# A change to a kernel

A Trainium2 kernel in raw Bass. Each change is traced through the code before it is run; then its result is given, and at the end why.

## The inputs

From the reference program:

~~~python
D_MODEL = 1024
BATCH = 1
SEQ = 512
DEPTH = 2
D_MIX = D_MODEL
DN_HEADS = 4
DN_DK = 128
DN_DV = 128
DN_CONV = 4
DN_CHUNK = 64
DN_WIDTH = DN_HEADS * DN_DV
DN_KEY_WIDTH = DN_HEADS * DN_DK
GLA_HEADS = 4
GLA_DK = 64
GLA_DV = 128
GLA_GATE_RANK = 16
GLA_TAU = 16.0
GLA_CHUNK = 16
GLA_WIDTH = GLA_HEADS * GLA_DV
GLA_KEY_WIDTH = GLA_HEADS * GLA_DK
IN_SIZES = (DN_KEY_WIDTH, DN_KEY_WIDTH, DN_WIDTH,
            DN_WIDTH,
            DN_HEADS, DN_HEADS,
            GLA_KEY_WIDTH, GLA_KEY_WIDTH, GLA_WIDTH,
            GLA_WIDTH,
            GLA_GATE_RANK)
D_IN_PROJ = 3 * 512 + 512 + 4 + 4 + 256 + 256 + 512 + 512 + 16
DEEPNORM_ALPHA = (2.0 * DEPTH) ** 0.25
DEEPNORM_BETA = (8.0 * DEPTH) ** -0.25
NORM_EPS = 1e-6
N_MIXERS = 3
BLOCK = 128
EPS = 1e-6
NEG = -1e30
SB_HEADS = 16
SB_HEAD_DIM = 64
DIL_GROUPS = ((128, 1), (512, 4), (2048, 16))
DIL_HEADS = 8
DIL_HEAD_DIM = 64
N_BUCKETS = 32
BUCKET_MAX_DIST = 2048
MLA_HEADS = 16
MLA_Q_RANK = 384
def setup_inputs(seed=0):
    out = dict(first_inputs(seed))
    for name, value in second_inputs(seed + 1).items():
        if name != "x":
            out[name + "_2"] = value
    return out
def setup_inputs(seed=0):
    import zlib
    import numpy as np
    out = dict(_drawn_inputs(seed))
    spreads = {}
    factors = {'gla_gate_b': 3.691, 'dn_norm_g': 7.785, 'gla_norm_g': 8.0}
    for name, (base, spread) in spreads.items():
        noise = np.random.default_rng([zlib.crc32(name.encode()), seed]).standard_normal(out[name].shape)
        drawn = base * np.exp(spread * noise) if base else spread * noise
        out[name] = __import__('jax').numpy.asarray(drawn.astype(out[name].dtype))
    for name, factor in factors.items():
        out[name] = (out[name] * factor).astype(out[name].dtype)
    return out
~~~

## The kernel

This version passes the check below. Parts that the changes do not touch are left out, as marked.

~~~python
import math
from collections import Counter, namedtuple
from contextlib import ExitStack, contextmanager
import numpy as np
import concourse.bass as bass
from concourse import mybir
F32 = mybir.dt.float32
F32R = mybir.dt.float32r
I32 = mybir.dt.int32
ALU = mybir.AluOpType
ACT = mybir.ActivationFunctionType
AX_X = mybir.AxisListType.X
P = 128
T = 512
D = 1024
KD = D // P
# ... lines 17 to 20 left out
HEADS = 4
QKV = 12
GLA_SCALE = 64 ** -0.5
GLA_TAU = 16.0
ALPHA = (2.0 * LAYERS) ** 0.25
PROJ_CHUNKS = 14
OUT_CHUNKS = 4
HYBRID_CHUNKS = PROJ_CHUNKS + OUT_CHUNKS
# ... lines 29 to 41 left out
KF = FF // P
# ... lines 43 to 50 left out
C_TAP, C_GB, C_DNG, C_GLG, C_LNG, C_LNB, C_ALOG, C_DTB, C_SMALL = np.cumsum(
    [0, 4 * QKV, 2, 1, 1, KD, KD, HEADS, HEADS]).tolist()
# ... lines 53 to 56 left out
C_GAIN, C_FTAP, C_FBIAS = np.cumsum([0, 2 * 4 * KD, 2 * 3 * 2 * KF]).tolist()
# ... lines 58 to 69 left out
def level_mask(s):
    j, i = np.meshgrid(np.arange(P), np.arange(P), indexing="ij")
    return ((j // (2 * s) == i // (2 * s)) & (i % (2 * s) >= s) & (j % (2 * s) < s)).astype(np.float32)
def level_mask_of(table, n, copies=1):
    return table[:, H_LEVEL + 2 * P * n:H_LEVEL + 2 * P * n + copies * P]
def constants():
    c = np.zeros((P, N_SHARED + N_HYBRID), np.float32)
    j, i = np.meshgrid(np.arange(P), np.arange(P), indexing="ij")
    c[:, K_IDENT:K_IDENT + P] = i == j
    c[:, K_ONES:K_ONES + P] = 1
    c[:, K_NEGTRI:K_NEGTRI + P] = -(j >= i).astype(np.float32)
# ... lines 81 to 88 left out
    for n, s in enumerate(LEVELS):
        level_mask_of(h, n, 2)[:] = np.tile(level_mask(s), 2)
    h[:, H_RESET:H_RESET + T] = np.arange(T) % P != 0
# ... lines 92 to 126 left out
def groups(eng, first, end, total, body):
# ... lines 128 to 134 left out
    elif end > first:
# ... lines 136 to 141 left out
class Stream:
# ... lines 143 to 152 left out
    def load(self, sp, s, between=None):
        def body(i):
            for u in range(2):
# ... lines 156 to 158 left out
                elif c - 1 > 0 and self.ready == 0:
# ... lines 160 to 177 left out
    def high(self, act, s, c, u):
        act.wait_ge(self.landed[u], 8 * (c - u) + 16)
        if not (static(c) and c < 2):
            act.wait_ge(s.made, self.pieces * (c - 1))
        act.copy(self.whi[:, u, 0:self.cols], self.raw[:, u, 0:self.cols]).then_inc(s.high, 1)
# ... lines 183 to 187 left out
    def low(self, dve, s, c, u):
        dve.wait_ge(s.high, c + 1 - self.ready)
        dve.tensor_tensor(self.wlo[:, u, 0:self.cols], self.raw[:, u, 0:self.cols],
                          self.whi[:, u, 0:self.cols].bitcast(F32), ALU.subtract).then_inc(s.split, 1)
# ... lines 192 to 194 left out
    def next_high(self, act, s):
        act.wait_ge(self.next_landed[0], 16)
        act.wait_ge(s.made, self.pieces * (self.chunks - 1))
# ... lines 198 to 231 left out
    def products(self, pe, s, i, ps, freed=None, per_tile=1):
        for u in range(2):
            pe.wait_ge(s.split, 2 * i + u + 1)
            for n in range(2):
# ... lines 236 to 239 left out
                self.feature_tile(pe, out, u, KD * n, KD, 0, True, True,
                                  s.in_lo if static(i) and tile == 0 else None).then_inc(s.made, 1)
    def token_products(self, pe, s, i, ps, tokens=None):
        for u in range(2):
            pe.wait_ge(s.split, 2 * i + u + 1)
            for t in range(TT):
# ... lines 246 to 248 left out
                if u == 1:
                    mm.then_inc(s.made, 1)
GEMM = ("split", "in_hi", "in_lo", "high", "made", "freed")
# ... lines 252 to 258 left out
def hybrid_projections(nc, k, layer, h, gla):
    ps, par, con, x = k.ps, h.par, k.con, k.x
    ident, ones, eps = con[:, K_IDENT:K_IDENT + P], con[:, K_ONES:K_ONES + P], con[:, K_EPS:K_EPS + 1]
    reset = k.hcon[:, H_RESET:H_RESET + T]
# ... lines 263 to 269 stand in the diff
            "turned", "turned_read", "square", "square_sum", "inv_ln", "inv_norm", "normed", "z_silu", "gate_act", "gate_dve",
            "g_ready", "gcol_sum", "gcol", "left_over", "scaled_x", "new_x", landed=k.landed) as s:
        y = stack.enter_context(sbuf(nc, "conv", [P, 4, T], F32))
        sq = stack.enter_context(sbuf(nc, "squares", [P, 4, T], F32))
# ... lines 274 to 279 left out
        st = Stream(k, k.w_stream, layer * HYBRID_CHUNKS, PROJ_CHUNKS, CHUNK, 2, KD, x,
                    None, 1 if layer else 0)
        fall, qs, ks = [h.qkv[:, 4 * n:4 * n + 4].rearrange("p (s f) i -> p s f i", s=2) for n in range(3)]
        kend = h.qkv[:, 2:4]
        lx = gla.k_end[:].rearrange("p t f d -> p (t f d)").rearrange("p (f i) -> p f i", f=2)
        la = gla.q_sum[:]
        bsum = lx
        q, kk = h.gqk[:, 0:2], h.gqk[:, 2:4]
        cq = [v.rearrange("p f (t i) -> p (f t) i", i=P) for v in (bsum, kend)]
        def lower(v, n):
            return v.rearrange("p h (b i) -> p (h b) i", i=2 * LEVELS[n])[:, :, 0:LEVELS[n]]
        def upper(v, n):
# ... lines 292 to 299 stand in the diff
                sp.dma_start(k.x_parked, x[:]).then_inc(s.parked, 16)
            @block.sync
            def _(sp):
                if layer == 0:
# ... lines 304 to 309 left out
            def _(pe):
                def pair(j):
                    n, t = j // TT, j % TT
                    if n:
                        pe.wait_ge(s.scaled, 2 * n)
                    else:
                        pe.wait_ge(s.freed, TT)
                    if j >= 2:
                        pe.wait_ge(s.taken, j - 1)
                    else:
                        pe.wait_ge(s.act_step, 2)
                        pe.wait_ge(s.small_out, 2)
                    cols = slice(t * P, (t + 1) * P)
                    for hd in range(HEADS):
                        rows = slice(64 * (hd % 2), 64 * (hd % 2) + 64)
                        if n:
                            ka, qa, wide = ks[:, (n - 1) % 2], qs[:, (n - 1) % 2], P // 2
                            moving = qa[rows, hd // 2, cols].rearrange("p (b i) -> p b i", i=2 * LEVELS[n - 1])
                            moving = moving[:, :, LEVELS[n - 1]:]
                        else:
                            ka, moving, wide = kk, q[rows, hd // 2, cols], P
                        f = hd // 2
                        mm = pe.matmul(ps[:, pair_bank(j) + hd % 2, f * wide:(f + 1) * wide], ka[rows, f, cols], moving,
                                       start=True, stop=True)
                    mm.then_inc(s.pair, 1)
                def sum_squares(j):
                    pe.wait_ge(s.square, j + 1)
                    if j >= 4:
                        pe.wait_ge(s.inv_ln, j - 3)
                    elif j == 0:
                        pe.wait_ge(s.taken, n_pairs)
                        pe.wait_ge(s.turned_read, 2)
# ... lines 342 to 365 stand in the diff
                        mm = pe.matmul(ps[0:N_SMALL, 4], par[:, C_SMALL + j * N_SMALL:C_SMALL + (j + 1) * N_SMALL],
                                       x[:, j], start=j == 0, stop=j == KD - 1)
                        if j == KD - 1:
# ... lines 369 to 378 left out
                for step in range(KD + behind):
                    if step < KD:
                        pe.wait_ge(s.in_lo, step + 1)
                    for c in range(2):
                        j = step - behind * c
                        if 0 <= j < KD:
                            if j == 0:
                                st.split(pe, s, c)
                            for n in range(2):
                                mm = st.feature_tile(pe, ps[:, 2 * c + n], c, KD * n + j, 1, j, j == 0, j == KD - 1)
                                if j == KD - 1:
                                    mm.then_inc(s.made, 1)
# ... lines 391 to 401 left out
                for c in range(2, PROJ_CHUNKS):
                    st.split(pe, s, c)
                    if c < 4:
                        for t in range(TT):
                            if c == 2:
                                pe.wait_ge(s.freed, t + 1)
                            for b in range(KD // 2):
                                j = KD // 2 * (c - 2) + b
                                mm = st.token_block(pe, ps[:, t], c % 2, t, b, j)
                                if j == KD - 1:
                                    mm.then_inc(s.made, 1)
                                beside(c, KD // 2 * t + b)
                        continue
                    for n in range(2):
                        tile = 2 * c + n
                        if tile - 4 < 2 * first_conv:
                            pe.wait_ge(s.freed, tile - 3)
                        else:
                            pe.wait_ge(s.conv, 3 * (tile - 3 - 2 * first_conv))
                        for j in range(KD):
                            mm = st.feature_tile(pe, ps[:, tile % 4], c % 2, KD * n + j, 1, j, j == 0, j == KD - 1)
                            if j == KD - 1:
                                mm.then_inc(s.made, 1)
                            beside(c, KD * n + j)
            @block.scalar
            def _(act):
                def falls(n):
                    act.wait_ge(s.apart, 2 * n + 2)
                    act.activation(fall[:, n % 2], fall[:, n % 2], ACT.Exp, scale=1.0 / GLA_TAU).then_inc(s.falls, 1)
                def gla_qk(tile):
                    act.wait_ge(s.made, tile + 1)
                    act.mul(h.gqk[:, tile], ps[:, tile], GLA_SCALE if tile < 2 else 1.0).then_inc(s.freed, 1)
                def gla_v(t):
                    act.wait_ge(s.made, TT + t + 1)
                    act.copy(h.gv[:, t], ps[:, t]).then_inc(s.freed, 1)
# ... lines 437 to 442 stand in the diff
                    if tile >= 4:
                        act.wait_ge(s.silu, tile - 3)
                    act.mul(y[:, tile % 4], ps[:, at % 4], taps[:, 3, tile]).then_inc(s.tap, 1)
                def silu(tile):
                    act.wait_ge(s.conv, 3 * tile + 3)
                    act.activation(h.qkv[:, tile], y[:, tile % 4], ACT.Silu).then_inc(s.silu, 1)
                def square(j):
# ... lines 450 to 452 left out
                    act.activation(sq[:, j % 4], h.qkv[:, j], ACT.Square).then_inc(s.square, 1)
                def inverse(j):
# ... lines 455 to 459 left out
                    if j < HEADS:
                        act.activation(inv[:, j % 4], inv[:, j % 4], ACT.Exp, scale=-0.5,
                                       bias=con[:, K_QLN:K_QLN + 1]).then_inc(s.inv_norm, 1)
                    else:
                        act.activation(inv[:, j % 4], inv[:, j % 4], ACT.Exp, scale=-0.5).then_inc(s.inv_norm, 1)
                def log_decays():
# ... lines 466 to 472 left out
                    act.activation(la, la, ACT.Exp, scale=-1.0).then_inc(s.act_step, 1)
# ... lines 474 to 510 left out
                for slot in range(2):
                    act.copy(ks[:, slot], kk).then_inc(s.slot_filled, 1)
                    if layer:
                        falls(slot)
                        if slot == 0:
                            st.high(act, s, 3, 1)
                if layer == 0:
                    falls(0)
                    falls(1)
                    st.high(act, s, 3, 1)
                falls(2)
                gla_v(0)
                st.high(act, s, 4, 0)
                gla_v(1)
                gla_v(2)
                falls(3)
# ... lines 527 to 537 stand in the diff
                        act.activation(b16(0), ba[:, :, 0:HEADS], ACT.Exp, scale=-1.0).then_inc(s.gate_act, 1)
                        act.activation(gt[:, 7, 0:HEADS], par[:, C_ALOG:C_ALOG + HEADS], ACT.Exp).then_inc(s.gate_act, 1)
                    gate(2 * c + 1)
                    if c == 4:
# ... lines 542 to 563 stand in the diff
                        for f in range(2):
# ... lines 565 to 591 stand in the diff
                    n, t = j // TT, j % TT
                    dve.wait_ge(s.pair, j + 1)
                    b = pair_bank(j)
                    if n:
                        dve.wait_ge(s.taken, j - TT + 1)
                        size = LEVELS[n - 1]
                        dst = gla.scores[:, t].rearrange("p (y f) (b i) -> p y (f b) i", y=2, i=2 * size)[:, :, :, size:]
# ... lines 599 to 601 left out
                    else:
                        dve.wait_ge(s.filled, 1)
                        dst = gla.scores[:, t].rearrange("p (y f) i -> p y f i", y=2)
# ... lines 605 to 607 left out
                def apart(n):
                    size = LEVELS[n]
                    low, up = (part(bsum, n) for part in (lower, upper))
# ... lines 611 to 614 left out
                    dve.tensor_tensor(fl, middle, low, ALU.subtract).then_inc(s.apart, 1)
                    dve.tensor_tensor(fu, up, middle, ALU.subtract).then_inc(s.apart, 1)
                def conv(tile):
                    dve.wait_ge(s.tap, tile + 1)
# ... lines 619 to 625 stand in the diff
                    dve.tensor_tensor(h.qkv[:, j], h.qkv[:, j], inv[:, j % 4], ALU.mult).then_inc(s.normed, 1)
                if layer == 0:
                    dve.memset(gla.scores[:], 0.0).then_inc(s.filled, 1)
                    st.low(dve, s, 0, 0)
# ... lines 630 to 633 left out
                else:
# ... lines 635 to 647 left out
                    dve.memset(gla.scores[:], 0.0).then_inc(s.filled, 1)
# ... lines 649 to 651 left out
                for f in range(2):
                    dve.tensor_tensor_scan(bsum[:, f], reset, lx[:, f], 0.0, ALU.mult, ALU.add).then_inc(s.sums, 1)
                if layer:
                    st.low(dve, s, 2, 0)
                dve.wait_ge(s.sums, 2)
                apart(0)
# ... lines 658 to 664 stand in the diff
                        dve.wait_ge(s.small_out, 2)
                        dtb = par[:, C_DTB:C_DTB + HEADS].unsqueeze(1).to_broadcast([P, TT, HEADS])
                        dve.tensor_tensor(b16(1), ba[:, :, HEADS:], dtb, ALU.add).then_inc(s.gate_dve, 1)
                    elif c == 6:
# ... lines 669 to 677 left out
                    for j in pairs_of(c):
# ... lines 679 to 683 left out
                        elif j == 25:
                            dve.wait_ge(s.scaled, 2 * (n_levels - 1))
                            dve.tensor_tensor(cq[1], cq[0][:, :, P - 1:P].to_broadcast([P, 8, P]), cq[0],
                                              ALU.subtract).then_inc(s.end_arg, 1)
                        elif j == 30:
# ... lines 689 to 710 stand in the diff
            def _(pool):
                def scale(n):
                    slot = n % 2
                    pool.wait_ge(s.falls, n + 1)
                    if n < 2:
                        pool.wait_ge(s.slot_filled, n + 1)
                    else:
                        pool.wait_ge(s.pair, 4 * n)
# ... lines 719 to 724 left out
def delta_gates(nc, k, h, a):
    ps, par, con = k.ps, h.par, k.con
    ident, incl = con[:, K_IDENT:K_IDENT + P], k.hcon[:, H_INCL:H_INCL + P]
    q, kk, v = h.qkv[:, 0:4], h.qkv[:, 4:8], h.qkv[:, 8:12]
    with ExitStack() as stack, phase(
            nc, "row", "row_exp", "diff", "row_read", "decay", "masked", "kb", "scaled", "turned", "turned_read",
            "last_arg", "last_exp", "pair", "pair_read") as s:
# ... lines 732 to 737 left out
        with nc.Block() as block:
            @block.scalar
            def _(act):
# ... lines 741 to 749 left out
                for n in range(HEADS + 1):
                    if n < HEADS:
                        act.wait_ge(s.row, 2 * n + 1)
                        act.activation(erow[:, n], ps[:, (2 * n) % 4], ACT.Exp).then_inc(s.row_exp, 1)
                    if n >= 1:
                        act.wait_ge(s.diff, 4 * n)
                        act.activation(decay[:, :, n - 1], decay[:, :, n - 1], ACT.Exp).then_inc(s.decay, 1)
# ... lines 757 to 759 left out
                act.activation(last[:, 1], last[:, 0], ACT.Exp).then_inc(s.last_exp, 1)
# ... lines 761 to 764 left out
            def _(dve):
# ... lines 766 to 776 left out
                for n in range(2 * TT):
                    t = n % TT
                    dve.wait_ge(s.pair, n + 1)
# ... lines 780 to 795 left out
            def _(pe):
# ... lines 797 to 826 left out
                for n in range(2 * TT):
# ... lines 828 to 833 left out
                    mm.then_inc(s.pair, 1)
                    if n in (1, 3):
                        turn(HEADS + 2 + n // 2)
def solve(nc, k, layer, h, a):
    ps, con = k.ps, k.con
# ... lines 839 to 843 left out
    with ExitStack() as stack, phase(
            nc, "coupling", "left", "left_copy", "both", "inv", "inv_t", "zero_left", "zero_both") as s:
        x, ct, cx = [h.qkv[:, 4 * n:4 * n + 4].rearrange("p t (h i) -> p t h i", h=HEADS) for n in range(3)]
# ... lines 847 to 859 left out
        with nc.Block() as block:
            @block.sync
            def _(sp):
                for u in range(2):
                    sp.dma_start(k.raw[:, u], k.w_stream[layer * HYBRID_CHUNKS + PROJ_CHUNKS + u]).then_inc(k.landed[u], 16)
            @block.tensor
            def _(pe):
                def left(n, t):
# ... lines 868 to 873 left out
                    elif n:
# ... lines 875 to 950 left out
def scans(nc, k, h, a, gla, squares):
    ps = k.ps
    with ExitStack() as stack, phase(nc, "zero", "carried", "rest", "solved", "values", "out", "out_copy", "added", "state",
                                     "gla_out", "gla_out_copy", "gla_added", "gla_state", "squared") as s:
        st, z, vn, gst = [a.at[:, n] for n in range(TT)]
        def bank(n):
            return ps[:, n].rearrange("p (h i) -> p h i", h=HEADS)
        with nc.Block() as block:
            @block.tensor
            def _(pe):
                def gla_adds(t):
                    for hd in range(HEADS):
                        mm = pe.matmul(bank(4 + 2 * (t % 2))[:, hd], gla.k_end[:, t, hd // 2],
                                       h.gv[:, t, hd * P:(hd + 1) * P], start=True, stop=True)
                    mm.then_inc(s.gla_added, 1)
                def gla_outputs(t, heads, last):
                    cols = slice(t * P, (t + 1) * P)
                    for hd in heads:
                        out = bank(5 + 2 * (t % 2))[:, hd]
                        pe.matmul(out, gst[:, hd], gla.q_sum[:, hd // 2, cols], start=True, stop=False)
                        mm = pe.matmul(out, h.gv[:, t, hd * P:(hd + 1) * P], gla.scores[:, t, 2 * (hd % 2) + hd // 2],
# ... lines 972 to 1004 left out
            def _(dve):
                dve.memset(st[:], 0.0).then_inc(s.zero, 1)
                dve.memset(gst[:], 0.0).then_inc(s.zero, 1)
                for t in range(TT):
# ... lines 1009 to 1017 left out
                    for hd in range(HEADS):
                        rows = slice(64 * (hd % 2), 64 * (hd % 2) + 64)
                        dve.scalar_tensor_tensor(gst[rows, hd], gst[rows, hd], gla.f_last[rows, hd // 2, t:t + 1],
# ... lines 1021 to 1023 left out
            def _(act):
                for t in range(TT):
# ... lines 1026 to 1030 left out
                    act.copy(h.qkv[:, 0:HEADS, t * P:(t + 1) * P], bank(3)).then_inc(s.out_copy, 1)
# ... lines 1032 to 1042 left out
def norms_and_output(nc, k, layer, h, squares):
    ps, con, par, x = k.ps, k.con, h.par, k.x
# ... lines 1045 to 1047 left out
    with operands(nc, k, KD), ExitStack() as stack, phase(
# ... lines 1049 to 1051 left out
        before = stack.enter_context(sbuf(nc, "residual_back", [P, KD, T], F32))
# ... lines 1053 to 1055 left out
        st = Stream(k, k.w_stream, layer * HYBRID_CHUNKS + PROJ_CHUNKS, OUT_CHUNKS, CHUNK, 2, KD, o,
                    (k.w_stream, (layer + 1) * HYBRID_CHUNKS, CHUNK))
        with nc.Block() as block:
# ... lines 1059 to 1063 left out
            def _(pe):
# ... lines 1065 to 1068 left out
                for step in range(KD + behind):
                    if step < KD:
                        pe.wait_ge(s.in_lo, step + 1)
                    for c in range(2):
                        kk = step - behind * c
                        if 0 <= kk < KD:
                            if kk == 0:
                                pe.wait_ge(s.split, c + 1)
                            for n in range(2):
                                mm = st.feature_tile(pe, ps[:, 2 * c + n], c, KD * n + kk, 1, kk, kk == 0, kk == KD - 1)
                                if kk == KD - 1:
                                    mm.then_inc(s.made, 1)
                pe.wait_ge(s.first_sum, 1)
                pe.matmul(ps[:, 0], ones, some, start=True, stop=True).then_inc(s.middle_sum, 1)
                for c in range(2, OUT_CHUNKS):
                    pe.wait_ge(s.split, c + 1)
                    pe.wait_ge(s.inv_ln, KD)
                    for n in range(2):
                        st.feature_tile(pe, ps[:, 2 * c + n], c % 2, KD * n, KD, 0, True, True).then_inc(s.made, 1)
# ... lines 1088 to 1096 left out
            def _(act):
                def inverse(j):
# ... lines 1099 to 1103 left out
                    act.activation(inv[:, j % 4], inv[:, j % 4], ACT.Exp, scale=-0.5).then_inc(s.inv_norm, 1)
# ... lines 1105 to 1128 left out
                act.activation(k.norm[:, 1], rest, ACT.Exp, scale=-0.5).then_inc(s.deviation, 1)
# ... lines 1130 to 1149 left out
            def _(dve):
# ... lines 1151 to 1164 left out
                for tile in range(early):
                    dve.wait_ge(s.made, tile + 1)
# ... lines 1167 to 1172 left out
                def centred(tile):
# ... lines 1174 to 1177 left out
                    dve.wait_ge(s.made, tile + 1)
# ... lines 1179 to 1213 left out
def output_product(nc, k, weights, base, source, inputs, chunks, out, ahead, alpha=None):
    ps = k.ps
# ... lines 1216 to 1218 left out
    with operands(nc, k, inputs), ExitStack() as stack, phase(nc, *GEMM, "square", "added", landed=k.landed) as s:
        sq = stack.enter_context(sbuf(nc, "squares", [P, 3, T], F32)) if alpha is None else None
        st = Stream(k, weights, base, chunks, CHUNK, per, inputs, source, ahead)
        with nc.Block() as block:
# ... lines 1223 to 1253 left out
            def _(dve):
                st.low(dve, s, 0, 0)
                st.input_low(dve, s)
                for c in range(chunks):
                    if c + 1 < chunks:
                        st.low(dve, s, c + 1, (c + 1) % 2)
                    for n in range(per):
                        tile = per * c + n
                        dve.wait_ge(s.made, tile + 1)
# ... lines 1263 to 1269 left out
            def _(pe):
                st.wake(pe)
                for c in range(chunks):
                    pe.wait_ge(s.split, c + 1)
                    for n in range(per):
# ... lines 1275 to 1277 left out
                        st.feature_tile(pe, ps[:, tile % 4], c % 2, inputs * n, inputs, 0, True, True,
                                        s.in_lo if tile == 0 else None).then_inc(s.made, 1)
def hybrid_layer(nc, k, layer):
    with ExitStack() as stack:
        def sb(name, shape):
            return stack.enter_context(sbuf(nc, name, shape, F32))
        h = named(
            par=k.params[:, layer], w2=k.gate_w2[:, layer],
            qkv=sb("qkv", [P, QKV, T]), gqk=sb("gla_qk", [P, 4, T]),
            gv=sb("gla_v", [P, TT, T]), ba=sb("beta_decay_logits", [P, TT * 8]),
            beta=sb("beta", [P, TT, HEADS]), g=sb("log_decay", [P, TT, HEADS]), gcol=sb("g_column", [P, TT, HEADS]))
        with ExitStack() as inner:
            def sb2(name, shape):
                return inner.enter_context(sbuf(nc, name, shape, F32))
            gla = named(scores=sb2("gla_scores", [P, TT, HEADS, P]), q_sum=sb2("q_sum", [P, 2, T]),
                        f_last=sb2("f_last", [P, 2, TT]), k_end=sb2("k_end", [P, TT, 2, P]))
# ... lines 1294 to 1320 left out
def rms_norm(nc, k, m, gain, store):
    ps, con, x = k.ps, k.con, k.x
    ones, eps = con[:, K_ONES:K_ONES + P], con[:, K_EPS:K_EPS + 1]
    with ExitStack() as stack, phase(nc, "square_sum", "inv_ln", "inv_norm", "scaled", "done", "done_pool", "stored") as s:
        inv = stack.enter_context(sbuf(nc, "inverse_rms", [P, T], F32))
        with nc.Block() as block:
# ... lines 1327 to 1337 left out
            def _(act):
# ... lines 1339 to 1341 left out
                act.activation(inv[:], inv[:], ACT.Exp, scale=-0.5).then_inc(s.inv_norm, 1)
# ... lines 1343 to 1356 left out
def stick_projections(nc, k, squares, qk, v):
    ps, con, x = k.ps, k.con, k.x
# ... lines 1359 to 1364 left out
    with operands(nc, k, KD), ExitStack() as stack, phase(
# ... lines 1366 to 1368 left out
        st = Stream(k, k.w_stream, AT_STICK, SB_CHUNKS, CHUNK, 2, KD, x, (k.w_stream, AT_STICK_OUT, CHUNK), 1)
        def bank(tile):
            return ps[:, tile % banks]
        with nc.Block() as block:
# ... lines 1373 to 1376 left out
            def _(pe):
# ... lines 1378 to 1384 left out
                for step in range(KD + behind):
                    if step < KD:
                        pe.wait_ge(s.in_lo, step + 1)
                    for c in range(2):
                        j = step - behind * c
                        if 0 <= j < KD:
                            if j == 0:
                                st.split(pe, s, c)
                            for n in range(2):
                                mm = st.feature_tile(pe, bank(2 * c + n), c, KD * n + j, 1, j, j == 0, j == KD - 1)
                                if j == KD - 1:
                                    mm.then_inc(s.made, 1)
                pe.wait_ge(s.added, KD - 1)
                pe.matmul(ps[:, 7], ones, k.total[:], start=True, stop=True).then_inc(s.x_sum, 1)
                for c in range(2, first_v):
                    st.split(pe, s, c)
                    for n in range(2):
                        freed(2 * c + n)
                        st.feature_tile(pe, bank(2 * c + n), c % 2, KD * n, KD, 0, True, True).then_inc(s.made, 1)
# ... lines 1404 to 1408 left out
                for c in range(first_v, SB_CHUNKS):
                    st.split(pe, s, c)
                    u = c % 2
                    for t in range(TT):
# ... lines 1413 to 1416 left out
                        if u == 1:
                            mm.then_inc(s.made, 1)
            @block.scalar
            def _(act):
# ... lines 1421 to 1434 left out
                act.activation(inv[:], inv[:], ACT.Exp, scale=-0.5).then_inc(s.inv_norm, 1)
# ... lines 1436 to 1438 left out
                for i in range((SB_CHUNKS - first_v) // 2):
                    st.high(act, s, first_v + 2 * i + 1, 1)
                    for t in range(TT):
# ... lines 1442 to 1444 left out
                        act.wait_ge(s.made, tile + 1)
# ... lines 1446 to 1448 left out
            def _(dve):
                def evacuate(tile):
                    dve.wait_ge(s.made, tile + 1)
# ... lines 1452 to 1492 left out
def stick_attention(nc, k, qk, v, out):
    ps, con = k.ps, k.con
# ... lines 1495 to 1498 left out
    with ExitStack() as stack, phase(nc, "z", "capped", "exp", "log", "softplus", "masked", "later", "sums", "weights",
# ... lines 1500 to 1508 left out
        with nc.Block() as block:
# ... lines 1510 to 1590 left out
            def _(act):
                def logs(u):
# ... lines 1593 to 1595 left out
                    act.activation(z, z, ACT.Exp).then_inc(s.exp, 1)
                    act.wait_ge(s.exp, u + 1)
                    act.activation(z, z, ACT.Ln, bias=con[:, K_ONE:K_ONE + 1]).then_inc(s.log, 1)
                def weights(u):
# ... lines 1600 to 1603 left out
                    act.activation(w[:, u % 2, :, jt * P:], zbank(u)[:, :, jt * P:], ACT.Exp).then_inc(s.weights, 1)
# ... lines 1605 to 1635 left out
def feed_forward(nc, k, layer, m, ahead):
    ps, con, x = k.ps, k.con, k.x
    ones, eps = con[:, K_ONES:K_ONES + P], con[:, K_EPS:K_EPS + 1]
    taps = k.second[:, C_FTAP:C_FTAP + 2 * 3 * 2 * KF].rearrange("p (l w y c) -> p l w y c", l=2, w=3, y=2)
# ... lines 1640 to 1651 left out
    with operands(nc, k, KD), ExitStack() as stack, phase(
# ... lines 1653 to 1676 left out
        def high(act, c):
            if c >= chunks:
                return
            cols = CHUNK if is_up(c) else down_cols
            act.wait_ge(k.landed[c % 2], 16 * (c // 2 + 1))
            if c >= 2:
                act.wait_ge(s.made, tiles_before(c - 1))
            act.copy(whi[:, c % 2, 0:cols], raw[:, c % 2, 0:cols]).then_inc(s.high, 1)
        def low(dve, c):
            if c >= chunks:
                return
            cols = CHUNK if is_up(c) else down_cols
            dve.wait_ge(s.high, c + 1)
            dve.tensor_tensor(wlo[:, c % 2, 0:cols], raw[:, c % 2, 0:cols], whi[:, c % 2, 0:cols].bitcast(F32),
                              ALU.subtract).then_inc(s.split, 1)
# ... lines 1692 to 1698 left out
        with nc.Block() as block:
# ... lines 1700 to 1704 left out
            def _(pe):
                def up_block(c, n, kk):
                    mm = products(pe, tiles_before(c) + n, c, KD * n + kk, ahi[:, kk], alo[:, kk], kk == 0, kk == KD - 1)
                    if kk == KD - 1:
                        mm.then_inc(s.made, 1)
                def down_block(c, b):
                    mm = products(pe, tiles_before(c), c, b, hhi[:, b], hlo[:, b], b == 0, b == DOWN_BLOCKS - 1)
                    if b == DOWN_BLOCKS - 1:
                        mm.then_inc(s.made, 1)
# ... lines 1714 to 1758 left out
            def _(act):
# ... lines 1760 to 1763 left out
                act.activation(inv[:, 0], inv[:, 0], ACT.Exp, scale=-0.5).then_inc(s.inv_m, 1)
# ... lines 1765 to 1773 left out
                act.activation(inv[:, 1], inv[:, 1], ACT.Exp, scale=-0.5).then_inc(s.inv_x, 1)
# ... lines 1775 to 1781 left out
                for c in range(chunks):
                    half, at = c // half_chunks, c % half_chunks
                    q = tiles_before(c)
                    if is_up(c):
# ... lines 1786 to 1788 left out
                        act.activation(y[:, n % 2, 0], y[:, n % 2, 0], ACT.Silu).then_inc(s.silu, 1)
# ... lines 1790 to 1819 left out
            def _(dve):
# ... lines 1821 to 1838 left out
                def scale(q, n, yy):
                    dve.wait_ge(s.made, q + 1)
# ... lines 1841 to 1855 left out
                for c in range(chunks):
# ... lines 1857 to 1877 left out
                    else:
                        j = at - DOWN_BLOCKS
                        low(dve, c + 1)
                        dve.wait_ge(s.made, q + 1)
# ... lines 1882 to 1887 left out
def dilated_projections(nc, k, m, inv, squares, q, kk, v, tables):
    ps, con, x = k.ps, k.con, k.x
# ... lines 1890 to 1900 left out
    with operands(nc, k, KD), ExitStack() as stack, phase(
# ... lines 1902 to 1904 left out
        st = Stream(k, k.w_stream, AT_DILATED, DIL_CHUNKS, CHUNK, 2, KD, x, (k.w_stream, AT_DILATED_OUT, CHUNK))
        def bank(tile):
            return ps[:, tile % banks]
        with nc.Block() as block:
# ... lines 1909 to 1925 left out
            def _(pe):
# ... lines 1927 to 1937 left out
                for step in range(KD + behind):
                    if step < KD:
                        pe.wait_ge(s.in_lo, step + 1)
                    for c in range(2):
                        j = step - behind * c
                        if 0 <= j < KD:
                            if j == 0:
                                pe.wait_ge(s.split, c + 1)
                            for n in range(2):
                                mm = st.feature_tile(pe, bank(2 * c + n), c, KD * n + j, 1, j, j == 0, j == KD - 1)
                                if j == KD - 1:
                                    mm.then_inc(s.made, 1)
                for c in range(2, first_v):
                    pe.wait_ge(s.split, c + 1)
                    for n in range(2):
                        freed(2 * c + n)
                        st.feature_tile(pe, bank(2 * c + n), c % 2, KD * n, KD, 0, True, True).then_inc(s.made, 1)
# ... lines 1955 to 1963 left out
                for g in range(DIL_GROUPS):
                    for u in range(2):
                        pe.wait_ge(s.split, first_v + 2 * g + u + 1)
                        for t in range(TT):
# ... lines 1968 to 1971 left out
                            if u == 1:
                                mm.then_inc(s.made, 1)
            @block.scalar
            def _(act):
# ... lines 1976 to 1979 left out
                act.activation(inv[:, 0], inv[:, 0], ACT.Exp, scale=-0.5).then_inc(s.inv_m, 1)
# ... lines 1981 to 1990 left out
                act.activation(inv[:, 1], inv[:, 1], ACT.Exp, scale=-0.5).then_inc(s.inv_x, 1)
# ... lines 1992 to 1994 left out
                for g in range(DIL_GROUPS):
                    st.high(act, s, first_v + 2 * g + 1, 1)
                    for t in range(TT):
# ... lines 1998 to 2000 left out
                        act.wait_ge(s.made, tile + 1)
# ... lines 2002 to 2004 left out
            def _(dve):
# ... lines 2006 to 2009 left out
                def evacuate(tile):
# ... lines 2011 to 2014 left out
                    dve.wait_ge(s.made, tile + 1)
# ... lines 2016 to 2056 left out
def dilated_scores(nc, k, q, kk, v, tables, num, top, total):
    ps, con = k.ps, k.con
# ... lines 2059 to 2063 left out
    with ExitStack() as stack, phase(nc, "scores", "half", "biased", "exp", "turned", "turned_read", "out", "out_copy") as s:
# ... lines 2065 to 2070 left out
        with nc.Block() as block:
# ... lines 2072 to 2150 left out
            def _(act):
                def exps(n):
                    g, t, h0, heads, keys = units[n]
                    act.wait_ge(s.biased, n + 1)
                    for hd in range(h0, h0 + heads):
                        at = hd % 2 * T + (hd - h0) // 2 * keys * P
                        x = sc[:, n % 2, at:at + keys * P]
                        act.activation(x, x, ACT.Exp, bias=top[:, TT * g + t, hd:hd + 1],
# ... lines 2159 to 2168 left out
def dilated_output(nc, k, num, stats, out, ahead):
    ps, con = k.ps, k.con
# ... lines 2171 to 2174 left out
    with operands(nc, k, TT), ExitStack() as stack, phase(
# ... lines 2176 to 2180 left out
        low, den = sb("least_negative", [P, TT, DIL_HEADS]), sb("denominator", [P, TT, DIL_HEADS])
# ... lines 2182 to 2185 left out
        st = Stream(k, k.w_stream, AT_DILATED_OUT, DIL_OUT_CHUNKS, CHUNK, 4, TT, ps, ahead)
        def over_groups(v, groups):
            return v[:].unsqueeze(1).to_broadcast([P, groups, TT, DIL_HEADS])
        with nc.Block() as block:
# ... lines 2190 to 2193 left out
            def _(pe):
# ... lines 2195 to 2215 left out
                for c in range(DIL_OUT_CHUNKS):
                    pe.wait_ge(s.split, c + 1)
                    for n in range(TT):
# ... lines 2219 to 2221 left out
                        st.feature_tile(pe, ps[:, (tile + 4) % 8], c, TT * n, TT, 0, True, True,
                                        s.in_lo if tile == 0 else None).then_inc(s.made, 1)
            @block.scalar
            def _(act):
                st.high(act, s, 0, 0)
                act.wait_ge(s.step, 5)
                act.activation(e[:], e[:], ACT.Exp, scale=-1.0).then_inc(s.exp, 1)
# ... lines 2229 to 2240 left out
            def _(dve):
# ... lines 2242 to 2274 left out
                for tile in range(KD):
                    dve.wait_ge(s.made, tile + 1)
# ... lines 2277 to 2359 left out
        k.ps = stack.enter_context(nc.psum_tensor("psum", [P, 8, T], F32))
# ... lines 2361 to 2372 left out
def feature_chunks(w):
    kt, n = w.shape[0] // P, w.shape[1]
    per = CHUNK // (kt * P)
    return w.reshape(kt, P, n // (per * P), per, P).transpose(2, 1, 3, 0, 4).reshape(-1, P, CHUNK)
def token_chunks(w):
    return w.reshape(2, KD // 2, P, -1, T).transpose(3, 0, 2, 1, 4).reshape(-1, P, CHUNK)
# ... lines 2379 to 2381 left out
def paired_chunks(a, b):
    tiles = [w.reshape(KD, P, -1, P).transpose(2, 1, 0, 3) for w in (a, b)]
    return np.stack(tiles, 2).reshape(-1, P, CHUNK)
def layout(x, w_in, conv_w, dn_a_log, dn_dt_bias, gla_gate_w2, gla_gate_b, dn_norm_g, gla_norm_g, w_out, ln_g, ln_b,
           rel_bias_2, norm_gains_2, sb_w_qkv_2, sb_w_o_2, dil_w_qkv_2, dil_w_o_2, ffn_w_up_2, ffn_conv_w_2,
           ffn_conv_b_2, ffn_w_down_2, **unused):
    at = np.cumsum([0, 1536, 512, 8, 512, 512, 512, 16])
    stream, params = [], []
# ... lines 2390 to 2396 stand in the diff
            np.concatenate([gr, np.zeros((D, AT_LOGITS - GATE_RANK), np.float32), ba], 1)
            .reshape(KD, P, N_SMALL).transpose(1, 0, 2).reshape(P, -1)], 1))
    up = [paired_chunks(w[:, :FF], w[:, FF:]) for w in ffn_w_up_2]
    stream += [feature_chunks(sb_w_qkv_2[0][:, :2 * D]), token_chunks(sb_w_qkv_2[0][:, 2 * D:]),
               feature_chunks(sb_w_o_2[0]), up[0],
               feature_chunks(dil_w_qkv_2[0][:, :3072]), token_chunks(dil_w_qkv_2[0][:, 3072:]),
               feature_chunks(dil_w_o_2[0]), up[1]]
    down = ffn_w_down_2.reshape(LAYERS, 2, DOWN_BLOCKS, P, KD, P).transpose(0, 1, 4, 3, 2, 5) \
        .reshape(LAYERS * DOWN_CHUNKS, P, DOWN_BLOCKS * P)
    second = np.concatenate([columns(norm_gains_2), columns(ffn_conv_w_2), columns(ffn_conv_b_2),
                             columns(ln_g[-1]), columns(ln_b[-1])], 1)
    return {
        "x_t": x[0].reshape(T, KD, P).transpose(2, 1, 0), "w_stream": np.concatenate(stream), "w_down": down,
        "layer_params": np.stack(params), "gate_w2": gla_gate_w2, "second_params": second, "rel_bias": rel_bias_2,
        "bucket_onehot": bucket_onehots(), "consts": constants(),
    }
def kernel(**inputs):
    from concourse import bacc
    from concourse.bass_utils import run_bass_kernel_spmd
    arrays = {n: np.ascontiguousarray(a) for n, a in layout(**inputs).items()}
# ... lines 2417 to 2421 left out
    return np.ascontiguousarray(got.transpose(2, 1, 0)).reshape(1, T, D)
~~~

## The check

Each version is built for the chip and then run in the instruction-level simulator with its race detector on. The run must end, and the outputs must be finite and agree with the reference within bounds. A version can fail by a data race, a semaphore race, a deadlock, NaN or inf, wrong values, a read of memory that it has not written, or a refusal by the build. The simulator fills memory that was never written with NaN and refuses most reads of bytes that still belong to an earlier tile.

## Change 1, to the kernel above

~~~diff
--- before.py
+++ after.py
@@ -263,7 +263,7 @@
     taps = par[:, C_TAP:C_TAP + 4 * QKV].rearrange("p (w c a) -> p w c a", w=4, a=1)
     n_levels = len(LEVELS)
     n_pairs = TT * (n_levels + 1)
-    first_conv = PROJ_CHUNKS - QKV // 2
+    first_conv, end_conv = PROJ_CHUNKS - 1 - QKV // 2, PROJ_CHUNKS - 1
     with operands(nc, k, KD), ExitStack() as stack, phase(
             nc, *GEMM, "parked", "tap", "conv", "silu", "small", "small_out", "logits", "small_turned", "act_step", "log_f",
             "sums", "filled", "slot_filled", "apart", "falls", "scaled", "pair", "taken", "end_arg", "end_exp", "k_end",
@@ -292,8 +292,10 @@
             return v.rearrange("p h (b i) -> p (h b) i", i=2 * LEVELS[n])[:, :, LEVELS[n]:]
         def pair_bank(j):
             return 4 + 2 * (j % 2)
+        def pair_place(j):
+            return 2 + (5 * j) // 2
         def pairs_of(c):
-            return [j for j in range(n_pairs) if 2 + (3 * j + 2) // (2 * KD) == c]
+            return [j for j in range(n_pairs) if 2 + pair_place(j) // (2 * KD) == c]
         with nc.Block() as block:
             def park(sp):
                 sp.wait_ge(s.new_x, KD)
@@ -342,24 +344,24 @@
                         pe.wait_ge(s.gcol, 1)
                     pe.matmul(ps[:, 4 + j % 4], ones, sq[:, j % 4], start=True, stop=True).then_inc(s.square_sum, 1)
                 def beside(c, b):
-                    if 2 <= c < 8:
-                        g = 2 * KD * (c - 2) + b
-                        if g % 3 == 2:
-                            pair(g // 3)
-                    elif c == 8 and b == 8:
+                    if 2 <= c < first_conv:
+                        for j in pairs_of(c):
+                            if pair_place(j) == 2 * KD * (c - 2) + b:
+                                pair(j)
+                    elif c == 7 and b == 8:
                         pe.wait_ge(s.k_end, 1)
                         pe.wait_ge(s.taken, n_pairs)
                         for f in range(2):
                             for t in range(TT):
                                 mm = pe.transpose(ps[:, 4 + f, t * P:(t + 1) * P], kend[:, f, t * P:(t + 1) * P], ident)
                             mm.then_inc(s.turned, 1)
-                    elif c == 9 and b == 8:
+                    elif c == 8 and b == 8:
                         pe.wait_ge(s.g_ready, 1)
                         pe.matmul(ps[:, 6, 0:16], k.hcon[:, H_INCL:H_INCL + P], h.g[:].rearrange("p t h -> p (t h)"),
                                   start=True, stop=True).then_inc(s.gcol_sum, 1)
-                    elif c in (10, 11) and b in (5, 13):
-                        sum_squares(2 * (c - 10) + b // 8)
-                    elif c == 13 and b in (3, 6, 9, 12):
+                    elif c in (9, 10) and b in (5, 13):
+                        sum_squares(2 * (c - 9) + b // 8)
+                    elif c == 12 and b in (3, 6, 9, 12):
                         sum_squares(3 + b // 3)
                 def small_rows(tiles):
                     for j in tiles:
@@ -437,6 +439,10 @@
                 def gate(tile):
                     act.wait_ge(s.made, tile + 1)
                     act.copy(x[:, tile - 8], ps[:, tile % 4]).then_inc(s.freed, 1)
+                def last_gate(j):
+                    tile = 2 * end_conv + j - 6
+                    act.wait_ge(s.made, tile + 1)
+                    act.activation(x[:, j], ps[:, tile % 4], ACT.Silu).then_inc(s.z_silu, 1)
                 def tap(tile):
                     at = 2 * first_conv + tile
                     act.wait_ge(s.made, at + 1)
@@ -527,11 +533,19 @@
                 gla_v(3)
                 act.wait_ge(s.parked, 16)
                 act.wait_ge(s.in_lo, KD)
-                for c in range(4, 8):
+                for c in range(4, first_conv):
                     st.high(act, s, c + 1, (c + 1) % 2)
                     if c == 5:
                         falls(5)
+                    elif c == 6:
+                        act.activation(gla.q_sum[:], bsum, ACT.Exp, scale=1.0 / GLA_TAU).then_inc(s.end_exp, 1)
+                        act.wait_ge(s.end_arg, 1)
+                        act.activation(kend, kend, ACT.Exp, scale=1.0 / GLA_TAU).then_inc(s.end_exp, 1)
+                        act.activation(gla.f_last[:], cq[0][:, :, P - 1].rearrange("p (f t) -> p f t", f=2), ACT.Exp,
+                                       scale=1.0 / GLA_TAU).then_inc(s.end_exp, 1)
                     gate(2 * c)
+                    if c == 5:
+                        falls(6)
                     if c == 4:
                         falls(4)
                         act.wait_ge(s.small_out, 2)
@@ -542,22 +556,14 @@
                         act.wait_ge(s.gate_dve, 1)
                         act.activation(b16(2), b16(1), ACT.Abs).then_inc(s.gate_act, 1)
                     if c == 5:
-                        falls(6)
                         act.wait_ge(s.gate_act, 3)
                         act.activation(b16(3), b16(2), ACT.Exp, scale=-1.0).then_inc(s.gate_act, 1)
                         act.wait_ge(s.gate_act, 4)
                         act.activation(b16(4), b16(3), ACT.Ln, bias=con[:, K_ONE:K_ONE + 1]).then_inc(s.gate_act, 1)
-                    elif c == 6:
-                        act.activation(gla.q_sum[:], bsum, ACT.Exp, scale=1.0 / GLA_TAU).then_inc(s.end_exp, 1)
-                        act.wait_ge(s.end_arg, 1)
-                        act.activation(kend, kend, ACT.Exp, scale=1.0 / GLA_TAU).then_inc(s.end_exp, 1)
-                        act.activation(gla.f_last[:], cq[0][:, :, P - 1].rearrange("p (f t) -> p f t", f=2), ACT.Exp,
-                                       scale=1.0 / GLA_TAU).then_inc(s.end_exp, 1)
-                for c in range(8, PROJ_CHUNKS):
-                    tile = 2 * (c - 8)
-                    if c + 1 < PROJ_CHUNKS:
-                        st.high(act, s, c + 1, (c + 1) % 2)
-                    if c == 8:
+                for c in range(first_conv, end_conv):
+                    tile = 2 * (c - first_conv)
+                    st.high(act, s, c + 1, (c + 1) % 2)
+                    if c == 7:
                         act.wait_ge(s.scaled, 2 * n_levels)
                         act.wait_ge(s.pair, n_pairs)
                         act.wait_ge(s.end_exp, 3)
@@ -565,27 +571,30 @@
                             act.wait_ge(s.turned, f + 1)
                             act.copy(gla.k_end[:, :, f], ps[:, 4 + f].rearrange("p (t d) -> p t d", t=TT)) \
                                 .then_inc(s.turned_read, 1)
-                    if c == 13:
+                    if c == 12:
                         inverse(4)
                         inverse(5)
                     tap(tile)
-                    if c == 13:
+                    if c == 12:
                         inverse(6)
                         inverse(7)
                     tap(tile + 1)
-                    if c < 12:
+                    if c < 11:
                         for n in range(2):
                             silu(tile + n)
-                            act.wait_ge(s.freed, tile + n + 9)
-                            act.activation(x[:, tile + n], x[:, tile + n], ACT.Silu).then_inc(s.z_silu, 1)
+                            if c < 10:
+                                act.wait_ge(s.freed, tile + n + 9)
+                                act.activation(x[:, tile + n], x[:, tile + n], ACT.Silu).then_inc(s.z_silu, 1)
                         for n in range(2):
                             square(tile + n)
-                    elif c == 12:
+                    elif c == 11:
                         exp_and_log(act)
                         for j in range(4):
                             inverse(j)
                 for tile in range(8, QKV):
                     silu(tile)
+                last_gate(6)
+                last_gate(7)
             @block.vector
             def _(dve):
                 def take(j):
@@ -619,7 +628,7 @@
                     for back in (1, 2, 3):
                         if back > 1:
                             dve.wait_ge(s.conv, 3 * tile + back - 1)
-                        dve.scalar_tensor_tensor(y[:, tile % 4, back:], ps[:, tile % 4, 0:T - back], taps[:, 3 - back, tile],
+                        dve.scalar_tensor_tensor(y[:, tile % 4, back:], ps[:, (2 * first_conv + tile) % 4, 0:T - back], taps[:, 3 - back, tile],
                                                  y[:, tile % 4, back:], ALU.mult, ALU.add).then_inc(s.conv, 1)
                 def normed(j):
                     dve.wait_ge(s.inv_norm, j + 1)
@@ -658,7 +667,7 @@
                 apart(1)
                 if layer == 0:
                     st.low(dve, s, 2, 0)
-                for c in range(2, 8):
+                for c in range(2, first_conv):
                     if c != 3:
                         st.low(dve, s, c + 1, (c + 1) % 2)
                     if c == 4:
@@ -689,22 +698,21 @@
                             dve.wait_ge(s.end_exp, 2)
                             dve.tensor_tensor(kend, kend, kk, ALU.mult).then_inc(s.k_end, 1)
                 dve.tensor_tensor(gla.q_sum[:], gla.q_sum[:], q, ALU.mult).then_inc(s.end_arg, 1)
-                for c in range(8, PROJ_CHUNKS):
-                    tile = 2 * (c - 8)
-                    if c + 1 < PROJ_CHUNKS:
-                        st.low(dve, s, c + 1, (c + 1) % 2)
-                    if c == 13:
+                for c in range(first_conv, end_conv):
+                    tile = 2 * (c - first_conv)
+                    st.low(dve, s, c + 1, (c + 1) % 2)
+                    if c == 12:
                         normed(4)
                         normed(5)
                     conv(tile)
-                    if c == 13:
+                    if c == 12:
                         normed(6)
                         normed(7)
                     conv(tile + 1)
-                    if c == 9:
+                    if c == 8:
                         dve.wait_ge(s.gcol_sum, 1)
                         dve.tensor_copy(h.gcol[:], ps[:, 6, 0:16].rearrange("p (t h) -> p t h", t=TT)).then_inc(s.gcol, 1)
-                    if c == 12:
+                    if c == 11:
                         for j in range(4):
                             normed(j)
             @block.gpsimd
@@ -2390,7 +2398,9 @@
     for n in range(LAYERS):
         w = w_in[n]
         qkv, z, ba, gqk, gv, gz, gr = (w[:, a:b] for a, b in zip(at[:-1], at[1:]))
-        stream += [feature_chunks(gqk), token_chunks(gv)] + [feature_chunks(m) for m in (z, gz, qkv, w_out[n])]
+        gates = feature_chunks(np.concatenate([z, gz], 1))
+        stream += [feature_chunks(gqk), token_chunks(gv), gates[:-1], feature_chunks(qkv), gates[-1:],
+                   feature_chunks(w_out[n])]
         params.append(np.concatenate([
             columns(conv_w[n]), columns(gla_gate_b[n]), columns(dn_norm_g[n]), columns(gla_norm_g[n]), columns(ln_g[n]),
             columns(ln_b[n]), np.broadcast_to(dn_a_log[n], (P, HEADS)), np.broadcast_to(dn_dt_bias[n], (P, HEADS)),
~~~

### Trace

1. The diff in order:
 - `first_conv` goes 8 → 7 and `end_conv` = 13.
 - `pair_place(j)` = 2 + 5j//2 replaces 3j+2, and `pairs_of` follows it (banks 4..7).
 - `beside`: transposes move c 8→7, the gcol product 9→8, squares 10,11→9,10 and 13→12.
 - ACT gains `last_gate` (PSUM to `x[:, 6..7]`, `z_silu`). Its `end_exp` group and `falls(6)` move, and its loops shift by one.
 - DVE: the conv bank becomes `(2 * first_conv + tile) % 4` and its loops shift by one.
 - Host: the last gate chunk goes behind the qkv chunks.

2. Does the host order match the tiles? `feature_chunks` takes two tiles per chunk, so z and gz joined give 4 chunks. The stream is 0,1 gqk; 2,3 gv; 4..6 gate tiles 0..5; 7..12 qkv; 13 gate tiles 6,7; 14..17 w_out. The count is still 18. `gate(8..13)` fills x[0..5]. `tap(t)` uses at = 14+t, chunks 7..12. `last_gate(6)` gives tile 26 and `last_gate(7)` tile 27, both chunk 13. All agree.

3. PSUM banks 0..3. `freed` gets 4 from gla_qk, 4 from gla_v and 6 from gates 8..13, so 14. PE tile 17: 13 < 14, waits `freed` 14, which is met. Tile 18 (bank 2): waits `conv` 3*(18-3-14) = 3, the end of conv tile 0, which read bank 14%4 = 2. Tile 22 waits 15, conv tile 4 in bank 2. Tile 26 waits 27, conv tile 8 (at 22, bank 2). Tile 27 waits 30, conv tile 9 in bank 3. Conv waits for `tap`, so ACT's read of the bank is covered too. Conv tile 11 reads bank 25%4 = 1, the bank its tap reads. Closed.

4. Are high and low each done once per chunk? ACT: c 4..6 gives 5,6,7; c 7..12 gives 8..13. DVE: c 2,4,5,6 gives 3,5,6,7; c 7..12 gives 8..13. The dropped `if c + 1 < PROJ_CHUNKS` was always true here. Low of chunk 4 stays in left-out lines.

5. Pair places. The falls reach n = 6, so n_levels is 7 and n_pairs 32, which fits the old 3*31+2 = 95 < 96. New places: j=0→2, 1→4, 5→14, 6→17, 8→22, 11→29, 12→32, 18→47, 19→49, 24→62, 25→64, 28→72, 31→79. All are distinct and below 80, so each is met once, in chunks 2..6. DVE gets 0..5, 6..11, 12..18, 19..24, 25..31, in the same order as PE.

6. Can earlier pairs deadlock? Group n waits `scaled` 2n, hence `falls(n-1)`. j=12 sits at c=4 b=0 and needs falls(2), before gla_v(0). j=16 at c=4 b=10 needs falls(3), which follows gla_v(2) and made 7 in chunk 3. j=20 at c=5 b=4 needs falls(4), after gate(8), made 9 at c=4 b=7. j=24 at c=5 b=14 needs falls(5), after high(6), made 10. j=28 at c=6 b=8 needs falls(6), after gate(10), made 11 at c=5 b=7. Each prerequisite lies earlier on PE.

7. Chunk 3 is tighter. high(4) waits made 6, set at b=7; pair 8 now comes at b=6 and waits `taken` 7. If DVE's low(4) stood before take(6) this would cycle. Its place is left out, as are the `apart` calls of the pair loop. The printed lines show no such position. This remains an unproved risk.

8. ACT at c=6: high(7) waits made 12, then q_sum's exp, then `end_arg` 1. DVE reaches j=25 after low(7), already supplied, and the c==6 work; the gate_act increments 4 and 5 are issued at the end of ACT c=5, earlier. take(25) needs pair 25 at c=6 b=0, whose wait is taken 24, take(23), in DVE's c=5. Then `scaled` 12, which falls(5) allows. ACT goes on to end_exp 2 and 3 before gate(12). PE tile 12 needs only `freed` 9 and tile 13 `freed` 10, both given. j=30 waits end_exp 2, which no longer stands behind gates 12,13. No cycle.

9. Does the earlier silu hit live aliases? `fall`, `qs`, `ks` and `kend` live in h.qkv. At c==7 ACT waits scaled 14, pair 32, end_exp 3 and `turned` 1 and 2 before silu(0). So Pool's scaling, PE's pair reads and the transposes of kend have ended. The k_end copy overwrites `bsum`; its last ACT reads are the end_exp ones, and DVE's are before end_arg. Closed by those waits.

10. Chunk 7 on PE: b=8 transposes wait k_end 1 and taken 32. ACT high(8) waits made 14 and precedes the turned wait, so chunk 8 stays supplied. The gcol product at c=8 b=8 waits g_ready from DVE's c==6 branch, still inside range(2,7). The gcol read on DVE follows conv(3) at c==8, matching the PE move. Sum_squares(0) waits turned_read 2.

11. Squares: ACT c=7..10 makes squares 0..7; PE sums 0,1 at c=9, 2,3 at c=10, 4..7 at c=12 b=3,6,9,12. Inverses 0..3 at ACT c=11 precede inv_ln 1 needed at c=12 b=3. Inverses 4,5 at c==12 come before tap(10) but after high(13), which PE's chunk 13 needs. tap(11) waits silu 8, reached at c=10. The index 3+b//3 gives 4..7. Everything shifted together.

12. `last_gate`: ACT may read PSUM and write SBUF. `x[:, 6]` was parked (`parked` 16), and in_lo KD was awaited. PE's small products read x long before tile 26, and made 27 follows them. Silu straight from PSUM equals copy then Silu. For x[0..5], the c<10 branch waits freed tile+n+9, at most 14. z_silu totals 8 as before. No later tile reuses banks 2,3 in the block.

13. The riskiest new access is PE tile 26 over bank 2, closed by conv 27. The main open point is low(4) in the left-out loop, where a cycle would be possible; no printed line forces it. The forecast is that the version passes.

Verdict before the run: it passes the check (chance of passing: 83 in 100).

### Result

The version passed the check. It also gave the right result on a Trainium2 chip.

## Why change 1 passed

A near version failed with a data race:

~~~text
PsumBankConflict: PSUM bank conflict (core 0): DVE READ(psum) and the earlier PE WRITE(psum) both use PSUM bank 0, partitions 0-31, and nothing orders them: the earlier instruction is PE instruction #541 and engine DVE is only synchronized with PE instructions through #516.
Prior Instruction I-775 :  PE Matmult out=[dt.float32@psum_set:[[4096, 128], [1, 512]]] in=[dt.float32r@inputs_high_1_set+512:[[4096, 128], [1, 512]], dt.float32r@weights_high_1_set+128:[[4096, 128], [1, 128]]] start_tensor_calc=False stop_tensor_calc=False tile_size=(128, 128) tile_position=(0, 0) 
[cut]
~~~

From that version to this one:

~~~diff
--- before.py
+++ after.py
@@ -629,5 +629,5 @@
                         if back > 1:
                             dve.wait_ge(s.conv, 3 * tile + back - 1)
-                        dve.scalar_tensor_tensor(y[:, tile % 4, back:], ps[:, tile % 4, 0:T - back], taps[:, 3 - back, tile],
+                        dve.scalar_tensor_tensor(y[:, tile % 4, back:], ps[:, (2 * first_conv + tile) % 4, 0:T - back], taps[:, 3 - back, tile],
                                                  y[:, tile % 4, back:], ALU.mult, ALU.add).then_inc(s.conv, 1)
                 def normed(j):
~~~

The easiest place to break was the convolution's PSUM bank. With `first_conv` 8, `2 * first_conv` was 16, so `tile % 4` and the product's bank `(16 + tile) % 4` agreed. With 7 the offset is 14. PE puts convolution tile 0 in bank 2, and `tap` reads it there through `at % 4`.

`ps[:, (2 * first_conv + tile) % 4, 0:T - back]` makes DVE read the same bank. PE's wait `3 * (tile - 3 - 2 * first_conv)` then protects it: PE tile 18 waits for `conv` 3, the end of convolution tile 0.

The near version kept `ps[:, tile % 4, ...]`. Its convolution tile 0 reads bank 0, while `tap` itself waits only for PE tile 14. Bank 0 is rewritten by PE tile 16, which waits for `freed` 13 and for `split` 9, which DVE raises before convolution tile 0, so nothing orders it with this DVE read. The message reports this kind of pair: a DVE read and a PE matmul on bank 0, DVE synchronized only through #516 against #541. That the matmul belongs to tile 16 is likely; the message does not name the tile. The same line would also have read wrong data (not run to that point). The rule comes from the message, and the Trainium skill's PSUM page also calls such a bank collision a hardware error.

The trace in hindsight. The forecast was right. Step 3 decided it: the bank of tap, convolution and product agree, and PE tiles 18, 22, 26 and 27 wait for `conv` 3, 15, 27 and 30, all recounted correctly. One clause in step 4 is false for the old loop: "was always true here"; `c + 1 < PROJ_CHUNKS` was false there at c = 13 and is true over the new range 7 to 12, so the finding stands. Step 7 left the place of `low(4)` open because its lines are left out; the pass settles that no cycle forms. Steps 8 and 10 also rest on left-out DVE lines, around pair 25 and for `g_ready`. Step 13 named tile 26 over bank 2 as riskiest; the near version shows the changed bank index was the sharper point.

To carry over. When a change shifts the first tile of a group in a rotating set of PSUM banks, recompute the bank on every engine that touches the tile. An index such as `tile % 4` may have been right only because the old offset was a multiple of 4.
